# A change to a kernel

A Trainium2 kernel in raw Bass. Each change is traced through the code before it is run; then its result is given, and at the end why.

## The inputs

From the reference program:

~~~python
D_MODEL = 1024
BATCH = 1
SEQ = 256
DEPTH = 1
HEAD_DIM = 64
FOX_HEADS = 8
NSA_HEADS = 8
NSA_KV_HEADS = 2
CMP_BLOCK = 32
CMP_STRIDE = 16
CMP_HIDDEN = 256
SLC_BLOCK = 64
SLC_TOPK = 16
WINDOW = 512
Q_BLOCK = 128
N_GROUPS = 4
EXPERTS_PER_GROUP = 4
N_EXPERTS = N_GROUPS * EXPERTS_PER_GROUP
TOP_K_IN_GROUP = 2
D_EXPERT = 512
RMS_EPS = 1e-6
NEG_INF = -1e30
FORCE_SCORE = 1e4
FOX_W = FOX_HEADS * HEAD_DIM
NSA_W = NSA_HEADS * HEAD_DIM
NSA_KV_W = NSA_KV_HEADS * HEAD_DIM
IN_COLS = (FOX_W, FOX_W, FOX_W, FOX_HEADS,
           NSA_W, NSA_KV_W, NSA_KV_W, NSA_KV_W, NSA_KV_W, NSA_KV_W, NSA_KV_W, 3 * NSA_HEADS,
           D_MODEL, D_MODEL)
D_IN = sum(IN_COLS)
DEPTH_2 = 2
EXPAND = 2
MIX_WIDTH = EXPAND * D_MODEL
HG_WIDTH = MIX_WIDTH // 2
HG_HEAD_DIM = 128
HG_HEADS = HG_WIDTH // HG_HEAD_DIM
HG_CHUNK = 64
ATT_WIDTH = MIX_WIDTH - HG_WIDTH
ATT_HEAD_DIM = 64
ATT_HEADS = ATT_WIDTH // ATT_HEAD_DIM
ATT_KV_HEADS = max(1, ATT_HEADS // 8)
WINDOW_2 = 128
def setup_inputs(seed=0):
    out = dict(first_inputs(seed))
    for name, value in second_inputs(seed + 1).items():
        if name != "x":
            out[name + "_2"] = value
    return out
def setup_inputs(seed=0):
    import zlib
    import numpy as np
    out = dict(_drawn_inputs(seed))
    spreads = {}
    factors = {'norm_mix_g': 3.344,
     'fox_q_g': 8.0,
     'fox_k_g': 8.0,
     'nsa_q_g': 8.0,
     'nsa_k_g': 8.0,
     'cmp_k_pos': 3.819,
     'b_group': 22.898,
     'b_router': 30.946,
     'lb_param_2': 50.584,
     'sinks_2': 21.055,
     'cmp_v_pos': 5.132,
     'norm_ffn_g': 3.996,
     'g_pre_2': 4.814,
     'g_post_2': 7.105,
     'g_head_2': 7.11}
    for name, (base, spread) in spreads.items():
        noise = np.random.default_rng([zlib.crc32(name.encode()), seed]).standard_normal(out[name].shape)
        drawn = base * np.exp(spread * noise) if base else spread * noise
        out[name] = jnp.asarray(drawn.astype(out[name].dtype))
    for name, factor in factors.items():
        out[name] = (out[name] * factor).astype(out[name].dtype)
    return out
~~~

## The kernel

This version passes the check below. Parts that the changes do not touch are left out, as marked.

~~~python
from contextlib import ExitStack
import numpy as np
import concourse.bass as bass
from concourse import mybir
from concourse.alu_op_type import AluOpType as ALU
ACT = mybir.ActivationFunctionType
F32 = mybir.dt.float32
F32R = mybir.dt.float32r
U32 = mybir.dt.uint32
I32 = mybir.dt.int32
AX = mybir.AxisListType.X
P = 128
S = 256
TT = S // P
D = 1024
KT = D // P
# ... lines 17 to 34 left out
AHEAD = 9
# ... lines 36 to 62 left out
T_Z, T_GATE, T_UP, T_OUT, T_MOE, T_L2 = 0, 24, 40, 48, 56, 248
# ... lines 64 to 166 left out
        self.engine, self.seen = engine, {}
    def wait_ge(self, sem, n):
        if n > self.seen.get(sem.name, 0):
            self.engine.wait_ge(sem, n)
            self.seen[sem.name] = n
# ... lines 172 to 183 left out
def build(nc, panels, x_in, prm_in, lay_in, pre_in, post_in, head_in, c1_in, c2_in, out):
    ctx = ExitStack()
    with ctx:
        V, A, T, G = nc.vector, nc.scalar, nc.tensor, nc.gpsimd
# ... lines 188 to 200 left out
        g_in, ident, x_tok = head[:, 0:KT], head[:, KT:KT + P], head[:, KT + P:KT + P + TT * D]
# ... lines 202 to 224 left out
        scr = sb("scr", 2048)
        stat = sb("stat", 1024)
# ... lines 227 to 239 left out
        ps = ctx.enter_context(nc.psum_tensor("ps", [P, 8, 512], F32))
        def bank(b, n=1):
            return ps[:, b, :] if n == 1 else ps[:, b:b + n, :].rearrange("p a b -> p (a b)")
        def prmc(name, a=0, b=None):
            lo, hi = PRM[name]
            return prm[:, lo + a:(hi if b is None else lo + b)]
        def c1(name):
            return cst[:, C1[name][0]:C1[name][1]]
# ... lines 248 to 275 left out
        ld_x, ld_x1, ld_prm, ld_c1, ld_lay, ld_c2, ld_pre, ld_post, st_out = (
            sem("ld_" + n) for n in ("x", "x1", "prm", "c1", "lay", "c2", "pre", "post", "out"))
# ... lines 278 to 283 left out
        dve_step, act_step, pool_step = sem("dve_step"), sem("act_step"), sem("pool_step")
        norm_sq, norm_ms, norm_rs, norm_x, norm_T, norm_hi, norm_lo = (
            sem("norm_" + n) for n in ("sq", "ms", "rs", "x", "T", "hi", "lo"))
        ffn_mm, ffn_sq, ffn_ms, ffn_rs, ffn_x, ffn_T, ffn_hi, ffn_lo = (
            sem("ffn_" + n) for n in ("mm", "sq", "ms", "rs", "x", "T", "hi", "lo"))
        x_new = sem("x_new")
# ... lines 290 to 302 left out
        logit_mm, logit_T, route_mm, soft_in, soft_e, own, rank_mm, flagged, chosen, weights, sel_T, sel_out, row_mm, rows = (
            sem(n) for n in ("logit_mm", "logit_T", "route_mm", "soft_in", "soft_e", "own", "rank_mm", "flagged", "chosen", "weights",
                             "sel_T", "sel_out", "row_mm", "rows"))
        rs_hi, rs_lo, comb_mm, comb = sem("rs_hi"), sem("rs_lo"), sem("comb_mm"), sem("comb")
# ... lines 307 to 321 left out
        dv, ac, po = Steps(dve_step), Steps(act_step), Steps(pool_step)
# ... lines 323 to 349 left out
        def tt(o, a, b, op):
            return V.tensor_tensor(o, a, b, op)
# ... lines 352 to 392 left out
        lg = small3(20)
        e16 = lg[:, :, 4:20].rearrange("p a (g j) -> p a g j", g=4)
        ge, gr, goh, gm, gi = small3(4), small(2), small3(4), small(2), small(2)
# ... lines 396 to 398 left out
        lg_T = buf_c[0:64, 0:TT * S]
# ... lines 400 to 409 left out
        pick_hi, pick_lo = zin_r[:, 0:TT * D], zin_r[:, TT * D:2 * TT * D]
# ... lines 411 to 426 left out
        def sp_program():
# ... lines 428 to 443 left out
            for a in range(TT):
                sp.wait_ge(x_new, 14 + 2 * a)
                nc.sync.dma_start(out[0, a * P:(a + 1) * P, :], x3[:, a, :]).then_inc(st_out, 16)
            sp.wait_ge(st_out, 32)
        def pe_program():
# ... lines 449 to 452 left out
            def turn128(o, a, n=P):
                return T.transpose(o, a, ident[0:n, 0:n])
# ... lines 455 to 613 left out
            def values(job):
# ... lines 615 to 622 left out
                for kt in range(2):
                    for e in range(2):
                        half, cc = slice(e * HD, (e + 1) * HD), c + e * HD
# ... lines 626 to 629 left out
            def compress(step):
                if step < 2:
# ... lines 632 to 636 left out
                    for a in range(TT):
                        m = turn128(ps[:, 7, a * P:(a + 1) * P], z3[:, a, zc:zc + P])
# ... lines 639 to 652 left out
                elif step == 5:
                    pe.wait_ge(cmp_a, 1)
                    for i in range(2):
                        m = turn128(ps[:, 7, i * P:(i + 1) * P], scr[:, i * P:(i + 1) * P])
                elif step == 6:
                    pe.wait_ge(cmp_v, 3)
                    pe.wait_ge(ld_prm, 16)
                    for c in range(2):
                        w2 = prmc(("w2_k", "w2_v")[c])
                        for i in range(2):
                            m = T.matmul(ps[0:64, 7, c * 64:(c + 1) * 64],
                                         scr[:, 512 + (2 * i + c) * 64:512 + (2 * i + c + 1) * 64],
                                         w2[:, i * 64:(i + 1) * 64], start=i == 0, stop=i == 1)
                elif step == 7:
                    pe.wait_ge(cmp_n, 1)
                    m = turn128(ps[0:64, 7, 0:64], scr[0:64, 768:832], 64)
# ... lines 669 to 674 left out
                elif step < 11:
# ... lines 676 to 679 left out
                    for r in range(PAIRS):
                        c = 1024 + (a * 4 + r) * 64
                        m = turn128(ps[0:64, (7, 2)[a], r * P:(r + 1) * P], scr[:, c:c + 64])
                else:
                    a = step - 11
                    pe.wait_ge(cmp_a, 3 + a)
                    m = T.matmul(ps[:, (7, 3)[a], :], vc_bd, scr[0:64, a * 512:(a + 1) * 512], start=True, stop=True)
# ... lines 687 to 701 left out
                m.then_inc(taken, 1)
            def op_rows(k, a):
                return hi3[:, k, a * P:(a + 1) * P], lo3[:, k, a * P:(a + 1) * P]
            def out_take(t, rows_at, k, start, stop):
                w = weights_of(t)
                for h in range(2):
# ... lines 708 to 716 stand in the diff
                            m = mm3(ps[:, 4 + 2 * a + h, :], op_rows(k, a), w[h], False, k == KT - 1)
                        if a == 1:
                            m.then_inc(taken, 1)
                    if a == 0:
                        m.then_inc(ffn_mm, 1)
# ... lines 722 to 758 stand in the diff
                                pe.wait_ge(rows, k - 3)
                            for y in (pick_hi, pick_lo):
                                m = T.matmul(ps[:, 3 + k % 4, :], y[:, a * D + k * P:a * D + (k + 1) * P],
                                             sel_r[:, a * 512:(a + 1) * 512], start=a == 0 and y is pick_hi,
                                             stop=a == 1 and y is pick_lo)
                            if a == 1:
# ... lines 765 to 772 left out
            def select_turns(i):
                pe.wait_ge(sel_out, i)
                for f in range(2):
                    for a in range(TT):
                        c = (a * 4 + 2 * i + f) * P
                        m = turn128(ps[:, 7, f * S + a * P:f * S + (a + 1) * P], sel[:, c:c + P])
                m.then_inc(sel_T, 1)
            def hidden_turn(e):
# ... lines 781 to 785 left out
                for k in range(4):
                    c = e % 2 * 512 + k * P
                    m = turn128(ps[:, 6, k * P:(k + 1) * P], hid[:, c:c + P])
                m.then_inc(hid_T, 1)
            def expert(t):
                g, r = divmod(t - T_MOE, MOE_TAKES)
# ... lines 792 to 819 left out
            def full_pass():
                for a in range(TT):
                    pe.wait_ge(f_x, 8 * a)
                    pe.wait_ge(f_add, 2 * a)
                    for k in range(KT):
                        m = turn128(ps[:, 4 + k // 4, k % 4 * P:(k % 4 + 1) * P], scr[:, a * D + k * P:a * D + (k + 1) * P])
                    m.then_inc(f_T, 1)
                    pe.wait_ge(f_x, 8 * (a + 1))
                    for n, (e, m_) in enumerate(full_order):
                        o, n_e = a * len(full_order) + n, a * N_EXP + e
                        pe.wait_ge(f_ld, 32 * (o + 1))
                        if m_ < 2:
# ... lines 832 to 838 left out
                            if m_ == 1:
                                pe.wait_ge(f_hid, n_e + 1)
                                pe.wait_ge(f_gate, n_e + 1)
                                for k in range(4):
                                    m = turn128(ps[:, 4, k * P:(k + 1) * P], full_h[:, k * P:(k + 1) * P])
# ... lines 844 to 1014 left out
        def dve_program():
            fed = [0]
            def feed(n):
                for p in pieces[fed[0]:n]:
                    if p.hi == "dve":
                        dve.wait_ge(*landed(p.load, p.part))
                        dve.wait_ge(taken, p.free)
                        V.tensor_copy(hi_of(p), raw_of(p)).then_inc(w_hi_done["dve"], 1)
                    if p.lo == "dve":
                        dve.wait_ge(w_hi_done[p.hi], p.hi_count)
                        tt(lo_of(p), raw_of(p), hi_of(p).bitcast(F32), ALU.subtract).then_inc(w_lo_done["dve"], 1)
                fed[0] = max(fed[0], n)
            def settle():
                dve.wait_ge(dv.sem, dv.n)
# ... lines 1029 to 1031 left out
            def norm_scale(a):
                dve.wait_ge(norm_rs, a + 1)
                for c in range(2):
                    o = slice(a * D + c * 512, a * D + (c + 1) * 512)
                    ts(scr[:, o], x_tok[:, o], stat[:, 2 + a:3 + a], None, ALU.mult).then_inc(norm_x, 1)
            def norm_los(a, c):
                dve.wait_ge(ld_x, 16)
                for k in range(4 * c, 4 * c + 4):
                    dve.wait_ge(norm_hi, k // 2 * 2 + 2 if a == 0 else KT + k // 4 * 4 + 4)
                    V.scalar_tensor_tensor(lo3[:, k, a * P:(a + 1) * P], norm_at(a, k),
                                           g_in[:, k:k + 1], hi3[:, k, a * P:(a + 1) * P].bitcast(F32), ALU.mult,
                                           ALU.subtract).then_inc(norm_lo, 1)
# ... lines 1044 to 1087 left out
            def log_in(_):
# ... lines 1089 to 1092 left out
                tt(lf, lx, la, ALU.subtract).then_inc(forget, 1)
                dve.wait_ge(po.sem, 2)
                by_pair = [y.rearrange("p (a r e) -> p a e r", a=TT, e=2) for y in (lx, la)]
                tt(fx.rearrange("p (a e r) -> p a e r", a=TT, e=2)[:, :, :, 0:4], *by_pair, ALU.subtract).then_inc(forget, 1)
            def fox_k_(_):
                for i in range(2):
                    dve.wait_ge(side_T, 3 + i)
                    ts(fox_k[:, i * 512:(i + 1) * 512], ps[:, 4 + i, :], prmc("fk_g"), None, ALU.mult).then_inc(side, 1)
# ... lines 1101 to 1103 left out
            def lower(_):
# ... lines 1105 to 1109 left out
                tt(e_l, lbp, m_both, ALU.subtract).then_inc(bound_x, 1)
# ... lines 1111 to 1115 left out
                tt(gw, gw, bc(prmc("g_ffn"), 20), ALU.mult).then_inc(route_w, 1)
                dve.wait_ge(route_hi, 1)
                tt(wr3[:, :, 32:52], gw, wr3[:, :, 0:20].bitcast(F32), ALU.subtract).then_inc(route_lo, 1)
# ... lines 1119 to 1136 left out
                tt(kf_l, e_l, fl_l, ALU.subtract).then_inc(bounds, 1)
            def nsa_side(n):
                kind = SIDES[n][1]
                dve.wait_ge(side_T, 6 + n)
                if kind == "q":
                    c = n // 2 * 512
                    ts(buf_b[:, c:c + 512], ps[:, side_bank(n), :], prmc("nq_g"), HD ** -0.5, ALU.mult, ALU.mult).then_inc(side, 1)
                else:
                    ts(win_k if kind == "window" else slc_k, ps[:, side_bank(n), 0:S], prmc("nk_g"), None, ALU.mult).then_inc(side, 1)
# ... lines 1146 to 1200 left out
            def values_out(job):
                o = value_of(job)
                dve.wait_ge(value_mm, job + (2 if ends(job) == 0 else 1))
                if job < FOX_JOBS:
                    hi, lo = fox_rows(job)
                    dve.wait_ge(value_hi, job + 1)
                    tt(lo, o, hi.bitcast(F32), ALU.subtract).then_inc(value_out, 1)
# ... lines 1208 to 1226 left out
            def up_split(_):
                for r in range(PAIRS):
                    dve.wait_ge(up_hi, r + 1)
                    o = operand(1024 + r * S, S)
                    tt(tm(o[1]), z3[:, :, ZNQ + r * P:ZNQ + (r + 1) * P], tm(o[0].bitcast(F32)),
                       ALU.subtract).then_inc(up_lo, 1)
            def att_split(arg):
                l, a = arg
                for h in range(2):
                    dve.wait_ge(split_hi, 4 * l + 2 * a + h + 1)
                    c = ZQA + h * 512
                    tt(att_lo[:, a, c:c + 512], zb3[:, a, c:c + 512],
                       att_hi[:, a * D + h * 512:a * D + (h + 1) * 512].bitcast(F32), ALU.subtract).then_inc(split_lo, 1)
            def cmp_weigh(_):
                sc3 = scr[:, 1024:1536].rearrange("p (h n) -> p h n", n=CMP_PAD)
# ... lines 1242 to 1244 left out
                dv(V.tensor_reduce(sm, sc3, AX, ALU.add))
                settle()
                dv(V.reciprocal(sm, sm))
# ... lines 1248 to 1251 left out
                dv(tt(fc3, fc3, bc(c1("any"), 8), ALU.mult))
                settle()
                tt(sc3, sc3, bc(fc, CMP_PAD), ALU.mult).then_inc(cmp_f, 1)
            def compress(step):
# ... lines 1256 to 1261 left out
                elif step == 2:
                    dve.wait_ge(cmp_v, 2)
                    dve.wait_ge(cmp_z, 2)
                    for c in range(2):
                        pos = prmc(("pos_k", "pos_v")[c])
# ... lines 1267 to 1272 left out
                elif step == 5:
                    dve.wait_ge(cmp_mm, 5)
                    V.tensor_copy(scr[:, 512:768], ps[:, 7, 0:256]).then_inc(cmp_v, 1)
                elif step == 6:
                    kcn, sq, ss = scr[0:64, 768:832], scr[0:64, 832:896], stat[0:64, 288:289]
# ... lines 1278 to 1284 left out
                    dv(V.tensor_reduce(ss, sq, AX, ALU.add))
# ... lines 1286 to 1289 left out
                elif step == 7:
                    dve.wait_ge(cmp_mm, 7)
                    for g in range(2):
                        i = ts(kc_bd[g * HD:(g + 1) * HD, g * 32:(g + 1) * 32], ps[0:64, 7, g * 32:(g + 1) * 32],
                               prmc("nk_g")[0:64, :], None, ALU.mult)
                    i.then_inc(cmp_v, 1)
                elif step == 8:
                    sc = scr[:, 1024:1536]
# ... lines 1298 to 1300 left out
                    tt(sc, ps[:, 7, :], c1("cmp"), ALU.add).then_inc(cmp_v, 1)
                    dve.wait_ge(cmp_v, 6)
                    dv(V.tensor_reduce(mx, sc3, AX, ALU.max))
                    settle()
                    tt(sc3, sc3, bc(mx, CMP_PAD), ALU.subtract).then_inc(cmp_s, 1)
# ... lines 1306 to 1311 left out
                    cmp_sums[0] += 1
            def ffn_sum(a):
                if a == 0:
                    dve.wait_ge(ffn_mm, 1)
                else:
                    dve.wait_ge(taken, T_MOE)
# ... lines 1318 to 1326 stand in the diff
                    ts(scr[:, o], x_tok[:, o], stat[:, 2 + a:3 + a], None, ALU.mult).then_inc(ffn_x, 1)
            def ffn_lo_(a):
                for c in range(2):
                    dve.wait_ge(ffn_hi, 2 * a + c + 1)
                    tt(lo3[:, 4 * c:4 * c + 4, a * P:(a + 1) * P], ps[:, 2 + 2 * a + c, :].rearrange("p (k t) -> p k t", k=4),
                       hi3[:, 4 * c:4 * c + 4, a * P:(a + 1) * P].bitcast(F32), ALU.subtract).then_inc(ffn_lo, 1)
# ... lines 1333 to 1343 stand in the diff
                    settle()
                    tt(e_, src, bc(smx, 4), ALU.subtract).then_inc(soft_in, 1)
                    dve.wait_ge(soft_e, n)
                    dv(V.tensor_reduce(r, e_, AX, ALU.add))
                    settle()
                    dv(V.reciprocal(r, r))
                def top1(src, oh, m, i_):
                    dv(V.tensor_reduce(m, src, AX, ALU.max))
                    settle()
                    dv(tt(oh, src, bc(m, 4), ALU.is_equal))
                    settle()
                    dv(tt(oh, oh, first, ALU.mult))
                    settle()
# ... lines 1357 to 1373 stand in the diff
                settle()
                for a in range(TT):
                    if a == 1:
                        dv(V.scalar_tensor_tensor(rank[:, 4:8], ps[:, 1, 8:12], -1.0, rank[:, 4:8], ALU.mult, ALU.add))
                        settle()
# ... lines 1379 to 1385 stand in the diff
                settle()
                dv(ts(over, over, 0.0, None, ALU.max))
                settle()
                dv(V.tensor_reduce(most, over, AX, ALU.max))
                settle()
                V.tensor_copy(flag[:, 0:1], most).then_inc(flagged, 1)
                dv(tt(pg, gm, gr, ALU.mult))
                dv(tt(sel4, e16, bc(goh, 4), ALU.mult))
                settle()
                dv(V.tensor_reduce(ein, sel4.rearrange("p a g j -> p a j g"), AX, ALU.add))
# ... lines 1396 to 1410 left out
                dv(V.reciprocal(msum, msum))
# ... lines 1412 to 1419 left out
                for a in range(TT):
                    tt(comb2.rearrange("p (a g j) -> p a g j", a=TT, g=4)[:, a, :, :], bc(goh[:, a, :], 4),
                       oh1[:, a, :].unsqueeze(1).to_broadcast([P, 4, 4]), ALU.mult).then_inc(weights, 1)
            def hidden_lo(e):
                dve.wait_ge(hid_hi, e + 1)
                o = operand(1024 + e % 2 * 512, 512)
                tt(o[1], ps[:, 6, :], o[0].bitcast(F32), ALU.subtract).then_inc(hid_lo, 1)
            def expert_out(t):
                g, r = divmod(t - T_MOE, MOE_TAKES)
# ... lines 1429 to 1434 left out
                if t == T_MOE + 4:
# ... lines 1436 to 1445 left out
                if kind == "down" and j == 3 and i == 3:
                    for h in range(2):
                        dve.wait_ge(group_hi, 2 * g + h + 1)
                        tt(out_lo[g][:, h * 512:(h + 1) * 512], ps[:, 4 + h, :],
                           out_hi[:, g * D + h * 512:g * D + (h + 1) * 512].bitcast(F32),
                           ALU.subtract).then_inc(group_out, 1)
# ... lines 1452 to 1472 left out
            def combine():
                def row_sum(b):
                    dve.wait_ge(back_mm, b + 1)
                    xs = x_tok[:, b * 512:(b + 1) * 512]
                    tt(xs, xs, ps[:, b, :], ALU.add).then_inc(x_new, 1)
# ... lines 1478 to 1597 left out
            def hg_turn(arg):
                l, j = arg
                for b in (2 * j, 2 * j + 1):
                    dve.wait_ge(back_hi, 4 * l + b + 1)
                    o = operand(b * 512, 512)
                    V.scalar_tensor_tensor(o[1], ps[:, b, :], lay_of(l, 0, 1), o[0].bitcast(F32), ALU.mult,
                                           ALU.subtract).then_inc(back_lo, 1)
            def y_part(l, a, h):
# ... lines 1606 to 1608 left out
                tt(scr[:, b * 512:(b + 1) * 512], ps[:, 4 + b, :], post[:, h * 512:(h + 1) * 512], ALU.mult).then_inc(tail_y, 1)
# ... lines 1610 to 1617 left out
            def y_add(l, a):
                dve.wait_ge(tail_y, 4 * l + 2 * a + 2)
                dve.wait_ge(tail_rs, 2 * l + a + 1)
                for h in range(2):
                    c = slice((2 * a + h) * 512, (2 * a + h + 1) * 512)
                    V.scalar_tensor_tensor(x_tok[:, c], scr[:, c], stat[:, 1012 + a:1013 + a], x_tok[:, c], ALU.mult,
                                           ALU.add).then_inc(x_new, 1)
# ... lines 1625 to 1628 left out
            def pre_scale(l, a):
                dve.wait_ge(ld_pre, 16 * (l + 1))
                dve.wait_ge(pre_rs, 2 * l + a + 1)
                for h in range(2):
                    c = slice((2 * a + h) * 512, (2 * a + h + 1) * 512)
                    V.scalar_tensor_tensor(scr[:, c], x_tok[:, c], stat[:, 4 + a:5 + a], g_row[:, h * 512:(h + 1) * 512],
                                           ALU.mult, ALU.mult).then_inc(pre_x, 1)
            def pre_los(l, a, c):
                dve.wait_ge(pre_hi, 4 * l + 2 * a + c + 1)
                tt(lo3[:, 4 * c:4 * c + 4, a * P:(a + 1) * P], ps[:, 4 + 2 * a + c, :].rearrange("p (k t) -> p k t", k=4),
                   hi3[:, 4 * c:4 * c + 4, a * P:(a + 1) * P].bitcast(F32), ALU.subtract).then_inc(pre_lo, 1)
# ... lines 1640 to 1651 left out
            def ahead(t):
                steps(t)
                feed(fed_at(t))
# ... lines 1655 to 1660 left out
            feed(2)
            norm_los(0, 0)
            feed(4)
            norm_los(0, 1)
            feed(8)
# ... lines 1666 to 1670 left out
            for t in range(T_Z, T_GATE):
# ... lines 1672 to 1678 left out
                if t == T_Z + 13:
                    behind(t)
                    feed(2 * t + AHEAD)
                    continue
                if t != T_Z + 10:
                    feed(2 * t + AHEAD)
# ... lines 1685 to 1688 left out
            for t in range(T_UP, T_OUT):
# ... lines 1690 to 1699 left out
                if which:
                    dve.wait_ge(out_free[b], 13 + i // 2)
                    tt(g[0], g[0], g[1], ALU.add).then_inc(mix, 1)
                    for n in ((i,) if i < 2 else (2, 3) if i == 3 else ()):
                        dve.wait_ge(mix_hi, n + 1)
                        o = operand(n * 512, 512)
                        tt(o[1], gates[:, 2 * n * S:(2 * n + 2) * S], o[0].bitcast(F32), ALU.subtract).then_inc(mix_lo, 1)
                behind(t)
# ... lines 1708 to 1721 stand in the diff
            for t in range(T_MOE, T_L2):
                feed(2 * t + AHEAD)
                expert_out(t)
            dve.wait_ge(flagged, 1)
            more = V.value_load(flag[0:1, 0:1], min_val=0, max_val=S)
            crowded(dve, "dve", more, far, full_pass)
            combine()
            for l in range(LAYERS):
# ... lines 1730 to 1746 left out
                feed(2 * t1 + 2)
                pre_sum(l + 1, 0)
                feed(2 * t1 + 3)
                pre_scale(l + 1, 0)
                feed(2 * t1 + 6)
# ... lines 1752 to 1757 left out
                feed(2 * t1 + 7)
                pre_sum(l + 1, 1)
                feed(2 * t1 + 8)
                pre_scale(l + 1, 1)
                feed(2 * t1 + 9)
                for c in range(2):
                    pre_los(l + 1, 1, c)
        def act_program():
            fed = [0]
            def copy(o, a, scale=1.0):
                return A.activation(o, a, ACT.Copy, scale=scale)
            def feed(n):
                for p in pieces[fed[0]:n]:
                    if p.hi == "act":
                        act.wait_ge(*landed(p.load, p.part))
                        act.wait_ge(taken, p.free)
                        copy(hi_of(p), raw_of(p)).then_inc(w_hi_done["act"], 1)
                fed[0] = max(fed[0], n)
            def norm_square(a):
                act.wait_ge((ld_x, ld_x1)[a], 16)
                A.activation(scr[:, a * D:(a + 1) * D], x3[:, a, :], ACT.Square,
                             accum_out=stat[:, a:a + 1]).then_inc(norm_sq, 1)
            def norm_his(a, c):
                for k in range(4 * c, 4 * c + 4):
                    act.wait_ge(norm_T, k // 2 + 1 if a == 0 else 4 + k // 4 + 1)
                    copy(hi3[:, k, a * P:(a + 1) * P], norm_at(a, k), g_in[:, k:k + 1]).then_inc(norm_hi, 1)
# ... lines 1784 to 1789 left out
            def lower(_):
                e_l = stat[:, 768:784]
                act.wait_ge(route_w, 1)
                copy(wr3[:, :, 0:20], prmc("w_route").rearrange("p (k n) -> p k n", k=KT)).then_inc(route_hi, 1)
# ... lines 1794 to 1810 left out
            def turn_out_(job):
                act.wait_ge(turn_mm, job + 1)
                act.wait_ge(value_mm, job - 1)
                copy(pt_of(job).rearrange("p (e c) -> p e c", e=2), ps[:, 4:6, 0:384]).then_inc(turn_out, 1)
# ... lines 1815 to 1825 left out
            def qf_on(arg):
# ... lines 1827 to 1829 left out
                c = slice(j * 1024, (j + 1) * 1024)
# ... lines 1831 to 1836 left out
            def values_out(job):
                if job < FOX_JOBS:
                    act.wait_ge(value_mm, job + 1)
                    copy(fox_rows(job)[0], value_of(job)).then_inc(value_hi, 1)
            def up_split(_):
                act.wait_ge(cmp_v, 8)
                for r in range(PAIRS):
                    act.wait_ge(value_out, 9 + r)
                    copy(tm(op_hi[:, 1024 + r * S:1024 + (r + 1) * S]),
                         z3[:, :, ZNQ + r * P:ZNQ + (r + 1) * P]).then_inc(up_hi, 1)
            def att_split(arg):
                l, a = arg
                act.wait_ge(value_out, L1_JOBS + SWA_PAIRS * (l + 1))
                for h in range(2):
                    c = ZQA + h * 512
                    copy(att_hi[:, a * D + h * 512:a * D + (h + 1) * 512], zb3[:, a, c:c + 512]).then_inc(split_hi, 1)
            def compress(step):
                if step == 4:
                    act.wait_ge(side, 9)
                    act.wait_ge(cmp_mm, step)
                    A.activation(scr[:, 0:256], ps[:, 7, 0:256], ACT.Gelu_apprx_tanh).then_inc(cmp_a, 1)
                elif step == 8:
                    act.wait_ge(cmp_s, 1)
                    A.activation(scr[:, 1024:1536], scr[:, 1024:1536], ACT.Exp).then_inc(cmp_a, 1)
                elif step in (9, 10):
# ... lines 1862 to 1864 left out
                    copy(scr[0:64, a * 512:(a + 1) * 512], ps[0:64, (7, 2)[a], :]).then_inc(cmp_a, 1)
            def expert_rows(g, h):
                if g == 0:
                    act.wait_ge(rows, 2 * h + 2)
                else:
                    act.wait_ge(taken, T_MOE + MOE_TAKES * (g - 1) + UP_AT[3] + 4)
                c = g * 1024 + h * 256
                copy(op_hi[:, h * 256:(h + 1) * 256], rows_in[:, c:c + 256]).then_inc(xg_hi, 1)
            def ffn_square(a):
                act.wait_ge(x_new, 2 * a + 2)
                A.activation(buf_d[:, a * D:(a + 1) * D], x_tok[:, a * D:(a + 1) * D], ACT.Square,
                             accum_out=stat[:, a:a + 1]).then_inc(ffn_sq, 1)
            def ffn_his(a):
                for c in range(2):
                    act.wait_ge(ffn_T, 2 * a + c + 1)
                    copy(hi3[:, 4 * c:4 * c + 4, a * P:(a + 1) * P],
                         ps[:, 2 + 2 * a + c, :].rearrange("p (k t) -> p k t", k=4)).then_inc(ffn_hi, 1)
            def pick_his(a):
                for c in range(2):
                    o = slice(a * D + c * 512, a * D + (c + 1) * 512)
                    act.wait_ge(ffn_x, 2 * a + c + 1)
                    copy(pick_hi[:, o], scr[:, o]).then_inc(rs_hi, 1)
# ... lines 1887 to 1897 stand in the diff
                        expert_rows(0, k // 2)
            def hidden_hi(e):
                act.wait_ge(hid_T, e + 1)
                c = 1024 + e % 2 * 512
                copy(op_hi[:, c:c + 512], ps[:, 6, :]).then_inc(hid_hi, 1)
            def expert_out(t):
                g, r = divmod(t - T_MOE, MOE_TAKES)
# ... lines 1905 to 1917 left out
                if kind == "down" and j == 3 and i == 3:
                    act.wait_ge(taken, t + 1)
                    for h in range(2):
                        copy(out_hi[:, g * D + h * 512:g * D + (h + 1) * 512], ps[:, 4 + h, :]).then_inc(group_hi, 1)
                if t - T_MOE in SELECT_AT:
                    n = SELECT_AT.index(t - T_MOE)
                    act.wait_ge(sel_T, n + 1)
                    copy(selT_r[:, n * 512:(n + 1) * 512], ps[:, 7, :]).then_inc(sel_out, 1)
# ... lines 1926 to 1929 left out
            def full_pass():
                for a in range(TT):
                    for k in range(KT):
                        act.wait_ge(f_T, a + 1)
                        copy(full_x[:, k * P:(k + 1) * P], ps[:, 4 + k // 4, k % 4 * P:(k % 4 + 1) * P],
                             prmc("g_ffn", k, k + 1)).then_inc(f_x, 1)
                    for n, (e, m) in enumerate(full_order):
# ... lines 1937 to 1945 left out
                        elif m == 1:
                            act.wait_ge(f_turn, n_e + 1)
                            copy(full_hT, ps[:, 4, :]).then_inc(f_hidT, 1)
            def level(arg):
# ... lines 1950 to 1956 left out
                for b in range(P >> lv):
                    rows = slice(2 * m * b, 2 * m * b + m)
                    i = copy(am_of(j)[rows, :, 2 * m * b + m:2 * m * (b + 1)], got[rows, :, b, :])
                i.then_inc(upper, 1)
            def cross(arg):
                l, j = arg
                act.wait_ge(cross_mm, 2 * l + j + 1)
                copy(buf_a[:, j * 512:(j + 1) * 512], ps[:, 2 + j, :]).then_inc(upper, 1)
            def hgrn_values(arg):
                l, j = arg
                act.wait_ge(hg_mm, 2 * l + j + 1)
                for a in range(TT):
                    copy(zb3[:, a, ZI + j * 512:ZI + (j + 1) * 512], ps[:, 2 + a, :]).then_inc(hg_out, 1)
                if l == 0 and j == 1:
                    nc.scalar.dma_start(g_row, pre_in[1].partition_broadcast(P)).then_inc(ld_pre, 16)
            def hg_turn(arg):
                l, j = arg
                for b in (2 * j, 2 * j + 1):
                    act.wait_ge(back_T, 4 * l + b + 1)
                    copy(op_hi[:, b * 512:(b + 1) * 512], ps[:, b, :], lay_of(l, 0, 1)).then_inc(back_hi, 1)
# ... lines 1977 to 1984 left out
            def pre_squares(l, a):
                for h in range(2):
                    b = 2 * a + h
                    act.wait_ge(x_new, 4 * (l + 1) + b + 1)
                    A.activation(buf_d[:, b * 512:(b + 1) * 512], x_tok[:, b * 512:(b + 1) * 512], ACT.Square,
                                 scale=D ** -0.5, accum_out=stat[:, b:b + 1]).then_inc(pre_sq, 1)
            def pre_his(l, a):
                for c in range(2):
                    act.wait_ge(pre_T, 4 * l + 2 * a + c + 1)
                    copy(hi3[:, 4 * c:4 * c + 4, a * P:(a + 1) * P],
# ... lines 1995 to 2003 left out
            def ahead(t):
                feed(fed_at(t))
# ... lines 2006 to 2016 left out
            feed(2)
            norm_his(0, 0)
            feed(4)
            norm_his(0, 1)
            feed(8)
# ... lines 2022 to 2028 left out
            for t in range(T_Z, T_GATE):
                feed(2 * t + AHEAD)
                steps(t, "turn_out")
                i, step = divmod(t, 4)
                if step == (3 if i else 0):
# ... lines 2034 to 2036 left out
                    copy(z3[:, 0, n * 512:n * 512 + cols], ps[:, 0, 0:cols]).then_inc(out_free[0], 1)
                steps(t, "scores_out")
                behind(t)
            for t in range(T_GATE, T_UP):
# ... lines 2041 to 2043 left out
                if f:
                    c = (4 * n + 2 * b) * S
                    act.wait_ge(taken, t + 1)
                    copy(gates[:, c:c + 512], ps[:, b, :]).then_inc(out_free[b], 1)
                behind(t)
            for t in range(T_UP, T_OUT):
                which, i = divmod(t - T_UP, 4)
                ahead(t)
                if which:
                    for n in ((i,) if i < 2 else (2, 3) if i == 3 else ()):
                        act.wait_ge(mix, n + 1)
                        if n >= 2:
                            act.wait_ge(taken, T_OUT)
                        copy(op_hi[:, n * 512:(n + 1) * 512], gates[:, 2 * n * S:(2 * n + 2) * S]).then_inc(mix_hi, 1)
                behind(t)
# ... lines 2059 to 2071 stand in the diff
                feed(2 * t + AHEAD)
                expert_out(t)
            act.wait_ge(flagged, 1)
            more = A.value_load(flag[0:1, 0:1], min_val=0, max_val=S)
            crowded(act, "act", more, far, full_pass)
            for l in range(LAYERS):
                t0, tok = T_L2 + L2_TAKES * l, TOK_L1 + TOK_L2 * l
                act.wait_ge(ld_lay, 32)
                if l == 0:
                    pre_squares(0, 0)
                    feed(2 * T_L2 + AHEAD)
# ... lines 2083 to 2085 left out
                act.wait_ge(x_new, 4 * l + 8)
                nc.scalar.dma_start(post, post_in[l].partition_broadcast(P)).then_inc(ld_post, 16)
                for t in range(t0, t0 + L2_TAKES - 3):
                    ahead(t)
                    r = t - t0
                    if r in (3, 7, 9, 37, 41):
                        c, n = {3: (ZQA, 512), 7: (ZQA + 512, 512), 9: (ZKA, 256), 37: (ZI, 512), 41: (ZI + 512, 512)}[r]
                        if r > 3:
                            act.wait_ge(tok_mm, tok + (7, 9, 37, 41).index(r) + 2)
                            copy(zb3[:, 0, c:c + n], ps[:, 0, 0:n]).then_inc(out_free[0], 1)
                        act.wait_ge(taken, t + 1)
                        copy(zb3[:, 1, c:c + n], ps[:, 1, 0:n]).then_inc(out_free[1], 1)
                    elif L_ZA <= r < L_QF and (r - L_ZA) % 2:
# ... lines 2099 to 2101 left out
                        copy(za[:, n * 512:(n + 1) * 512], ps[:, n % 2, :]).then_inc(out_free[n % 2], 1)
                    elif L_QF <= r < L_IH and (r - L_QF) % 2:
# ... lines 2104 to 2107 left out
                        copy((Q if n < 4 else K)[:, c:c + 512], ps[:, b, :]).then_inc(out_free[b], 1)
# ... lines 2109 to 2117 left out
                if l + 1 == LAYERS:
                    feed(2 * t1)
                    y_squares(l, 1)
                    return
                feed(2 * t1 + 3)
                pre_squares(l + 1, 0)
                feed(2 * t1 + 6)
                pre_his(l + 1, 0)
                y_squares(l, 1)
                feed(2 * t1 + 8)
                pre_squares(l + 1, 1)
                feed(2 * t1 + 9)
                pre_his(l + 1, 1)
        def pool_program():
            fed = [0]
            def feed(n):
                for p in pieces[fed[0]:n]:
                    if p.lo == "pool":
                        pool.wait_ge(w_hi_done[p.hi], p.hi_count)
                        G.tensor_tensor(lo_of(p), raw_of(p), hi_of(p).bitcast(F32),
                                        ALU.subtract).then_inc(w_lo_done["pool"], 1)
                fed[0] = max(fed[0], n)
# ... lines 2140 to 2156 left out
            def expert_rows(g, h):
# ... lines 2158 to 2160 left out
                G.tensor_tensor(o[1], rows_in[:, c:c + 256], o[0].bitcast(F32), ALU.subtract).then_inc(xg_lo, 1)
# ... lines 2162 to 2179 left out
            feed(5)
            for t in range(T_Z, T_OUT):
                feed(2 * t + AHEAD)
                behind(t)
            for t in range(T_OUT, T_MOE):
                feed(2 * t + AHEAD)
# ... lines 2186 to 2191 stand in the diff
                G.tensor_tensor(pick_lo[:, o], scr[:, o], pick_hi[:, o].bitcast(F32), ALU.subtract).then_inc(rs_lo, 1)
            for h in range(4):
                expert_rows(0, h)
            for t in range(T_MOE, T_L2):
                feed(2 * t + AHEAD)
                g, r = divmod(t - T_MOE, MOE_TAKES)
# ... lines 2198 to 2201 left out
            for l in range(LAYERS):
                for t in range(T_L2 + L2_TAKES * l, T_L2 + L2_TAKES * (l + 1)):
                    feed(2 * t + AHEAD)
# ... lines 2205 to 2238 left out
def shape_constants():
# ... lines 2240 to 2258 left out
    fold = np.tile(np.eye(32, 20), (4, 1))
    c1 = np.concatenate([ntri, causal, dist_, *cmp_, *any_, first, np.broadcast_to(np.arange(P), (P, P)), fold], 1).astype(f)
# ... lines 2261 to 2270 left out
    assert c1.shape[1] == C1_W and c2.shape[1] == C2_W
    return c1, c2
# ... lines 2273 to 2351 left out
~~~

## The check

Each version is built for the chip and then run in the instruction-level simulator with its race detector on. The run must end, and the outputs must be finite and agree with the reference within bounds. A version can fail by a data race, a semaphore race, a deadlock, NaN or inf, wrong values, a read of memory that it has not written, or a refusal by the build. The simulator fills memory that was never written with NaN and refuses most reads of bytes that still belong to an earlier tile. The race detector takes semaphore waits and drains, with what follows from them, as order. Queue order serves between TensorE's matmuls and transposes, except in the row-tile case below; on another engine it does not order a compute instruction's write after an earlier compute instruction's read, whatever the distance. It also counts as data races, when nothing orders them, two engines on one PSUM bank and 32-partition quadrant, reads included; two matmuls from different row tiles of one tiling mode into one bank and quadrant; and two Pool instructions in which different Q7 cores both read or both write the same 16 partitions, the cores being counted from each operand's start partition. A wait on an engine's compute instruction covers its earlier compute instructions. Most reads of SBUF or PSUM bytes last written under another tensor's name are refused, padding included.

## Change 1, to the kernel above

~~~diff
--- before.py
+++ after.py
@@ -708,9 +708,18 @@
                     for a in range(TT):
                         m = mm3(ps[:, 4 + 2 * a + h, :], rows_at(k, a), w[h], start, stop)
                 m.then_inc(taken, 1)
+            def ffn_turns(a):
+                for c in range(2):
+                    pe.wait_ge(x_new, 2 * a + c + 1)
+                    for i in range(4):
+                        o = a * D + (4 * c + i) * P
+                        m = turn128(ps[:, 2 + 2 * a + c, i * P:(i + 1) * P], x_tok[:, o:o + P])
+                    m.then_inc(ffn_T, 1)
             def last_takes_1():
                 for a in range(TT):
                     for k in range(KT - 4, KT):
+                        if a == 1 and k == KT - 2:
+                            ffn_turns(0)
                         w = weights_of(T_MOE - KT + k)
                         pe.wait_ge(mix_lo, k // 2 + 1)
                         for h in range(2):
@@ -722,37 +731,34 @@
             def idle_products(n, b):
                 for _ in range(n):
                     T.matmul(ps[:, b, :], wr[:, 0:P], wr[:, :], start=True, stop=True)
+            def fold(a):
+                pe.wait_ge(logit_T, a + 1)
+                for y in range(2):
+                    m = T.matmul(ps[:, 1, 64 + a * 20:64 + (a + 1) * 20], lg_T[:, a * S + y * P:a * S + (y + 1) * P],
+                                 c1("fold")[0:64, :], start=y == 0, stop=y == 1)
+                m.then_inc(route_mm, 1)
             def route():
                 pe.wait_ge(route_lo, 1)
                 for a in range(TT):
                     if a:
-                        idle_products(4, 1)
-                    for c in range(2):
-                        pe.wait_ge(ffn_x, 2 * a + c + 1)
-                        for i in range(4):
-                            o = a * D + (4 * c + i) * P
-                            m = turn128(ps[:, 2 + 2 * a + c, i * P:(i + 1) * P], scr[:, o:o + P])
-                        m.then_inc(ffn_T, 1)
-                    idle_products(4, a)
+                        ffn_turns(1)
+                        fold(0)
+                        idle_products(1, 6)
                     for k in range(KT):
                         pe.wait_ge(ffn_lo, 2 * a + k // 4 + 1)
                         m = T.matmul(ps[0:64, 0, a * S:(a + 1) * S], wr3[:, k, :], op_both[:, :, k, a * P:(a + 1) * P],
                                      start=k == 0, stop=k == KT - 1)
                     m.then_inc(logit_mm, 1)
-                for a in range(TT):
-                    pe.wait_ge(logit_T, a + 1)
-                    for y in range(2):
-                        m = T.matmul(ps[:, 1, 64 + a * 20:64 + (a + 1) * 20], lg_T[:, a * S + y * P:a * S + (y + 1) * P],
-                                     c1("fold")[0:64, :], start=y == 0, stop=y == 1)
-                m.then_inc(route_mm, 1)
+                idle_products(2, 6)
+                fold(1)
                 idle_products(6, 0)
                 pe.wait_ge(own, 1)
                 T.matmul(ps[:, 1, 0:8], ntri[:, 0:P], goh2, start=True, stop=True)
                 T.matmul(ps[:, 1, 8:16], ntri[:, P:2 * P], goh2, start=True, stop=True).then_inc(rank_mm, 1)
-                idle_products(4, 0)
-                pe.wait_ge(rs_lo, 4)
+                idle_products(5, 0)
                 for k0 in (0, 4):
                     for a in range(TT):
+                        pe.wait_ge(rs_lo, 2 * (a + 1))
                         pe.wait_ge(chosen, 4 * (a + 1))
                         for k in range(k0, k0 + 4):
                             if k0 and a == 0:
@@ -1318,9 +1324,10 @@
                 for b in (2 * a, 2 * a + 1):
                     xs = x_tok[:, b * 512:(b + 1) * 512]
                     tt(xs, xs, ps[:, 4 + b, :], ALU.add).then_inc(x_new, 1)
-            def ffn_scale(a):
+            def ffn_mean(a):
                 dve.wait_ge(ffn_sq, a + 1)
                 rstd_in(stat[:, 2 + a:3 + a], stat[:, a:a + 1], D).then_inc(ffn_ms, 1)
+            def ffn_scale(a):
                 dve.wait_ge(ffn_rs, a + 1)
                 for c in range(2):
                     o = slice(a * D + c * 512, a * D + (c + 1) * 512)
@@ -1333,11 +1340,10 @@
             def logit_out(a):
                 dve.wait_ge(logit_mm, a + 1)
                 V.tensor_copy(lg_T[:, a * S:(a + 1) * S], ps[0:64, 0, a * S:(a + 1) * S]).then_inc(logit_T, 1)
-            def pick_los(a):
-                for c in range(2):
-                    o = slice(a * D + c * 512, a * D + (c + 1) * 512)
-                    dve.wait_ge(rs_hi, 2 * a + c + 1)
-                    tt(pick_lo[:, o], scr[:, o], pick_hi[:, o].bitcast(F32), ALU.subtract).then_inc(rs_lo, 1)
+            def pick_los(c):
+                o = slice(c * 512, (c + 1) * 512)
+                dve.wait_ge(rs_hi, c + 1)
+                tt(pick_lo[:, o], scr[:, o], pick_hi[:, o].bitcast(F32), ALU.subtract).then_inc(rs_lo, 1)
             def route():
                 def softmax4(src, e_, r, n):
                     dv(V.tensor_reduce(smx, src, AX, ALU.max))
@@ -1357,17 +1363,14 @@
                     dv(V.tensor_reduce(i_, oh, AX, ALU.max))
                     settle()
                     return tt(oh, oh, bc(i_, 4), ALU.is_equal)
-                dve.wait_ge(route_mm, 1)
-                dv(tt(lg, ps[:, 1, 64:104].rearrange("p (a n) -> p a n", a=TT),
-                      prmc("b_route").unsqueeze(1).to_broadcast([P, TT, 20]), ALU.add))
+                for a in range(TT):
+                    dve.wait_ge(ffn_rs, a + 1)
+                    dve.wait_ge(route_mm, a + 1)
+                    dv(V.scalar_tensor_tensor(lg[:, a, :], ps[:, 1, 64 + 20 * a:84 + 20 * a], stat[:, 2 + a:3 + a],
+                                              prmc("b_route"), ALU.mult, ALU.add))
                 settle()
                 top1(lg[:, :, 0:4], goh, smx, gi).then_inc(own, 1)
                 tt(ge, lg[:, :, 0:4], bc(smx, 4), ALU.subtract).then_inc(soft_in, 1)
-                dve.wait_ge(soft_e, 1)
-                dv(V.tensor_reduce(gm, ge, AX, ALU.max))
-                dv(V.tensor_reduce(gr, ge, AX, ALU.add))
-                settle()
-                dv(V.reciprocal(gr, gr))
                 dve.wait_ge(rank_mm, 1)
                 dve.wait_ge(own, 1)
                 dv(ts(rank, ps[:, 1, 0:8], -1.0, -1.0, ALU.mult, ALU.add))
@@ -1379,7 +1382,12 @@
                     for i in range(4 * a, 4 * a + 4):
                         ts(sel_r[:, i * P:(i + 1) * P], c1("slot"), rank[:, i:i + 1], goh2[:, i:i + 1], ALU.is_equal,
                            ALU.mult).then_inc(chosen, 1)
-                feed(2 * (T_MOE - 1) + AHEAD)
+                feed(2 * (T_MOE - 2) + AHEAD)
+                dve.wait_ge(soft_e, 1)
+                dv(V.tensor_reduce(gm, ge, AX, ALU.max))
+                dv(V.tensor_reduce(gr, ge, AX, ALU.add))
+                settle()
+                dv(V.reciprocal(gr, gr))
                 dv(ts(over, ps[:, 1, 8:12], -1.0, -float(P), ALU.mult, ALU.add))
                 settle()
                 dv(V.scalar_tensor_tensor(over, ps[:, 1, 12:16], -1.0, over, ALU.mult, ALU.add))
@@ -1708,14 +1716,15 @@
             for t in range(T_OUT, T_MOE - 3):
                 feed(2 * t + AHEAD)
             ffn_sum(0)
+            ffn_mean(0)
             ffn_scale(0)
-            feed(2 * (T_MOE - 3) + AHEAD)
+            ffn_lo_(0)
+            pick_los(0)
             ffn_sum(1)
-            ffn_lo_(0)
-            ffn_scale(1)
-            pick_los(0)
             logit_out(0)
             ffn_lo_(1)
+            pick_los(1)
+            ffn_mean(1)
             logit_out(1)
             route()
             far = V.mark_branch_hint_location()
@@ -1887,11 +1896,12 @@
             def route():
                 act.wait_ge(soft_in, 1)
                 A.activation(ge, ge, ACT.Exp).then_inc(soft_e, 1)
+                feed(2 * (T_MOE - 1) + AHEAD)
                 for k in range(KT):
                     act.wait_ge(row_mm, k + 1)
                     copy(rin[:, k, :, :], ps[:, 3 + k % 4, :].rearrange("p (g n) -> p g n", g=4),
                          prmc("g_ffn", k, k + 1)).then_inc(rows, 1)
-                    if k == 2:
+                    if k == 3:
                         act.wait_ge(soft_in, 2)
                         A.activation(pe_, pe_, ACT.Exp).then_inc(soft_e, 1)
                     if k % 2:
@@ -2059,13 +2069,17 @@
             for t in range(T_OUT, T_MOE - 3):
                 feed(2 * t + AHEAD)
             ffn_square(0)
+            ffn_his(0)
+            pick_his(0)
             feed(2 * (T_MOE - 3) + AHEAD)
-            ffn_his(0)
+            ffn_his(1)
             ffn_square(1)
-            pick_his(0)
-            ffn_his(1)
+            feed(2 * (T_MOE - 2) + AHEAD)
+            act.wait_ge(ffn_rs, 2)
+            for c in range(2):
+                o = slice(D + c * 512, D + (c + 1) * 512)
+                copy(scr[:, o], x_tok[:, o], stat[:, 3:4]).then_inc(ffn_x, 1)
             pick_his(1)
-            feed(2 * (T_MOE - 1) + AHEAD)
             route()
             far = A.mark_branch_hint_location()
             for t in range(T_MOE, T_L2):
@@ -2186,6 +2200,8 @@
             for a in range(TT):
                 pool.wait_ge(ffn_ms, a + 1)
                 rstd_pow(stat[:, 2 + a:3 + a]).then_inc(ffn_rs, 1)
+            pool.wait_ge(soft_in, 1)
+            pool.wait_ge(rs_lo, 2)
             for c in range(2):
                 o = slice(D + c * 512, D + (c + 1) * 512)
                 pool.wait_ge(rs_hi, 3 + c)
~~~

### Trace

1. The hunks, in the diff's order.
 - PE `ffn_turns(a)`: transposes from `x_tok` into banks 2+2a and 3+2a, waits `x_new`, increments `ffn_T`. `ffn_turns(0)` moves inside `last_takes_1` at a=1, k=6.
 - PE `fold(a)`: bank 1, columns 64+20a, waits `logit_T`, one `route_mm` increment per a. `fold(0)` goes before the a=1 logits. Idle products around the logits move to bank 6, and the `rs_lo` wait is split into 2 and 4.
 - DVE: `ffn_scale` is split into `ffn_mean` and `ffn_scale`, and `pick_los(c)` covers a=0 only.
 - DVE `route`: `lg` is formed per a from bank 1, scaled by `stat[:, 2+a]`. The `soft_e` block moves below `chosen`, and the feed drops to T_MOE-2.
 - DVE main order changes, and one feed is removed.
 - ACT `route`: a feed is added, and the second Exp moves from k=2 to k=3.
 - ACT main order changes. ACT writes `scr[D:2D]` and increments `ffn_x`.
 - Pool: waits `soft_in` 1 and `rs_lo` 2.

2. Arithmetic: do raw `x_tok` logits give the same result? The scale is one factor per token, and tokens are the partitions of `lg`. `ps * stat[:, 2+a:3+a] + b_route` restores the factor before the bias. `g_ffn` is already folded into `wr3` by `tt(gw, gw, bc(prmc("g_ffn"), 20), ALU.mult)`. The slice 64+20a to 84+20a matches the `fold` output. The values are sound.

3. Does `ffn_his(0)` overwrite operands of the output takes that are still running? At a=1, k=6 all a=0 matmuls precede the transposes on PE, and a wait on `ffn_T` 1 covers them. The matmuls left, k=6 and 7, read `hi3[:, k, 128:256]`. ACT writes `hi3[:, 0:4, 0:128]` and then `hi3[:, 4:8, 0:128]`, which is disjoint. `lo3` follows the same split. The takes use banks 4 to 7, the transposes 2 and 3. That suspicion fails.

4. `x_new`: `ffn_sum(0)` waits `ffn_mm` 1, reads banks 4 and 5, and increments to 1 and 2. `ffn_turns(0)` waits for exactly those. `ffn_sum(1)` waits `taken` T_MOE, reads banks 6 and 7, and increments to 3 and 4. `ffn_turns(1)` waits 3 before writing bank 4 and 4 before bank 5, and bank 4 was read before `x_new` 1. `idle_products(1, 6)` comes after `x_new` 4, so DVE has finished with bank 6.

5. `scr[D:2D]` and `ffn_x`: DVE increments 1 and 2. ACT increments 3 and 4 only after `ffn_rs` 2, which needs `ffn_ms` 2 from DVE, issued after its own `ffn_x` increments. Waits 3 and 4 in `pick_his(1)` can be met only by ACT's writes, and they also order its own read after its write. `copy` takes a `[P,1]` scale, as the Trainium skill's page on ScalarE allows for pointer operands.

6. `rs_lo`: DVE gives 1 and 2. Pool waits 2 before its own increments 3 and 4. PE waits 2, then 4. Each threshold has one meaning.

7. Is there a cycle in the waits?
 - DVE `ffn_scale(0)` needs Pool's `ffn_rs` 1, which comes after Pool's feeds to 2(T_MOE-1)+9.
 - ACT now reaches its T_MOE-3 feed only after `pick_his(0)`, which waits `ffn_x` 1.
 - A piece numbered 2T_MOE+1 or 2T_MOE+2 with hi on ACT and lo on Pool would close a cycle: Pool, ACT, DVE, Pool.
 - The table of pieces is left out, so this stays undecided.
 - The remaining chain runs: `ffn_T` 2, `ffn_hi` 2, `ffn_lo` 2, `logit_mm` 1, `x_new` 4, `ffn_T` 4, `ffn_hi` 4, `ffn_sq` 2, `ffn_ms` 2, `ffn_rs` 2. Each link depends only on earlier ones. `logit_T` 1 comes before `ffn_lo` 3 on DVE, and PE's `fold(0)` needs only that.

8. Bank 0: PE's a=1 logit matmuls write `ps[0:64, 0, 256:512]` while DVE may read columns 0:256. `fold(0)` waits `logit_T` 1, which DVE raises on finishing that read, and `fold(0)` precedes the a=1 matmuls. `fold(1)` likewise waits `logit_T` 2 before `idle_products(6, 0)`. This is ordered.

9. Bank 1: can DVE read it while PE writes it?
 - DVE's stream is `logit_out(1)`, which raises `logit_T` to 2, and then `route()`. For a=0 that is `dve.wait_ge(ffn_rs, 1)`, already met, then `dve.wait_ge(route_mm, 1)`, then a `scalar_tensor_tensor` reading `ps[:, 1, 64:84]` on all 128 partitions.
 - `route_mm` reached 1 with `fold(0)`, before the a=1 logits.
 - PE's stream after `logit_mm` 2 is `idle_products(2, 6)`, then `fold(1)`: `pe.wait_ge(logit_T, 2)` and two matmuls into `ps[:, 1, 84:104]`, all 128 partitions, raising `route_mm` to 2.
 - Both sides are released by the completion of `logit_out(1)`, or earlier. The a=0 read does not wait for `route_mm` 2; only the a=1 read does. `fold(1)` waits on nothing that the a=0 read raises, because `dv(...)` increments `dve_step` and PE's fold has no wait on it.

10. Would disjoint columns or PE order excuse it? The Trainium skill's page on PSUM says a collision goes by bank and 32-partition quadrant, disjoint columns included, and is raised for a TensorE write against a VectorE read. Here bank 1 and all four quadrants coincide. The idle products in bank 6 only take time and create no order. The old code had one `route_mm` increment after both folds, so DVE read `lg` from bank 1 after all fold writes there. Splitting the increment removed that edge.

11. The remaining uses of bank 1: `rank_mm` matmuls wait `own`, raised by `top1` after both `lg` reads have been settled, so those are ordered. `over` reads bank 1 after `rank_mm`, and the row products use banks 3 to 6.

12. Row products: PE waits `rows` k-3 before reusing a bank, and ACT's second Exp at k=3 waits `soft_in` 2. DVE raises that after `soft_e` 1, which ACT gave before the loop. No cycle appears there.

13. Weighing: the bank 1 pair, DVE's a=0 `lg` read against PE's `fold(1)`, is unordered on every schedule, and the detector counts it as a bank conflict. The Pool feed cycle of step 7 rests on unprinted assignments and is only possible. The forecast is a data race on PSUM bank 1.

Verdict before the run: it fails with a data race (chance of passing: 5 in 100).

### Result

The version failed with a data race.

~~~text
PsumBankConflict: PSUM bank conflict (core 0): PE WRITE(ps) and the earlier DVE READ(ps) both use PSUM bank 1, partitions 0-31, and nothing orders them: the earlier instruction is DVE instruction #413 and engine PE is only synchronized with DVE instructions through #412.
Prior Instruction I-9575 : DVE TensorScalarPtr wait:S[route_mm]>=1 out=[dt.float32@stat_67_set+384:[[1024, 128], [1, 20]]] in=[dt.float32@ps_set+576:[[4096, 128], [1, 20]], dt.float32@stat_67_set+2:[[1024, 128], [1, 1]], dt.float32@prm_55_set+60:[[512, 128], [1, 20]]] op0=AluOpType.mult reverse0=False op1=AluOpType.add reverse1=False apply_transpose=False is_tensor_scalar_addr=False is_scalar_tensor_tensor=True is_tensor_tensor_scan=False negate_second_output=False  update:S[dve_step]++1
Current Instruction I-2591 :  PE Matmult wait:S[logit_T]>=2 out=[dt.float32@ps_set+596:[[4096, 128], [1, 20]]] in=[dt.float32@cst_56_set+2438:[[2458, 64], [1, 20]], dt.float32@buf_c_62_set+256:[[2048, 64], [1, 128]]] start_tensor_calc=True stop_tensor_calc=False tile_size=(64, 128) tile_position=(0, 0) 
~~~

## Trying a fix

Step 9 found it: I-9575 (DVE #413), released by route_mm>=1, reads columns 64:84 (offset 576) of bank 1; I-2591 is fold(1)'s first matmul at offset 596, released by logit_T>=2. Both reads must follow both folds, so the DVE wait becomes TT.

~~~diff
--- before.py
+++ after.py
@@ -1366,5 +1366,5 @@
                 for a in range(TT):
                     dve.wait_ge(ffn_rs, a + 1)
-                    dve.wait_ge(route_mm, a + 1)
+                    dve.wait_ge(route_mm, TT)
                     dv(V.scalar_tensor_tensor(lg[:, a, :], ps[:, 1, 64 + 20 * a:84 + 20 * a], stat[:, 2 + a:3 + a],
                                               prmc("b_route"), ALU.mult, ALU.add))
~~~

Both lg reads now follow route_mm 2, the completion of the last fold, and the rank matmuls still wait for own, raised after those reads. fold(1) needs only logit_T 2, so no cycle arises. A hidden fault remains possible: rows 4 is now raised before ACT waits for soft_in 2, so it no longer covers the over reads of bank 1 against the first expert takes, whose banks are left out. Chance of passing: 83 in 100.

The patched version passed the check.

The run confirms that the conflict is gone and the rank matmuls and the end follow without deadlock; the patched version was not run on a chip. The patch cures the fault, but gives up the a=0 read's early start, so the split `route_mm` increment no longer serves it. "Both reads must follow both folds" is too strong: a separate free bank for one fold, or a wait that holds `fold(1)` until the a=0 read has completed, would also do. The forecast's risk about `rows` 4, resting on left-out banks, did not show.

## Why change 1 failed

The rule that decides the case comes from the check and from the PSUM page of the Trainium skill: two engines on one bank and 32-partition quadrant need an order between them, disjoint columns included. Before the change, one `route_mm` increment after both folds put every DVE read of `lg` behind every fold write.

A chip would be exposed to harm: the completion of `logit_out(1)` releases `fold(1)`, the a=0 read is the next instruction on DVE, and the page measures `PSUM_COLLISION` (status 1004), with mostly wrong data for the reader, when such accesses overlap. Whether they overlap here is not run.

The trace in hindsight. The forecast before the first run was right, by the real cause. Step 9 decided it by following what releases each side, and step 10 supplied the bank rule. Step 7 rested on the unprinted table of pieces and said so: 2(T_MOE-4)+9 gives 2T_MOE+1 and 2(T_MOE-3)+9 gives 2T_MOE+3, so its two piece numbers are right. The patched version keeps that feed order and runs to the end, so the possible cycle does not exist in the simulator. It also keeps the raw `x_tok` logits, the ACT-written half of `scr` and the split `rs_lo` wait, which settles steps 2 to 6 for the check.

To carry over. When one semaphore increment after several PSUM writes is split so that a reader can start earlier, check that the writer's later matmuls into the same bank and quadrant are ordered against that early read, even where the columns are disjoint.
